# A change to a kernel

A Trainium2 kernel in raw Bass. Each change is traced through the code before it is run; then its result is given, and at the end why.

## The inputs

From the reference program:

~~~python
D_MODEL = 1024
BATCH = 1
SEQ = 512
DEPTH = 2
N_HEADS = 8
Q_LORA = 256
KV_LORA = 128
QK_NOPE = 64
QK_ROPE = 32
QK_DIM = QK_NOPE + QK_ROPE
V_DIM = 64
ATTN_WIDTH = N_HEADS * V_DIM
ROPE_THETA = 10000.0
Q_BLOCK = 128
D_SSM = 512
GROUP_CH = 16
N_GROUPS = D_SSM // GROUP_CH
STATE = 64
DT_MIN = 0.001
DT_MAX = 0.1
D_FF = ((8 * D_MODEL + 3 * 256 - 1) // (3 * 256)) * 256
IN_COLS = Q_LORA + KV_LORA + QK_ROPE + D_SSM + 2 * D_MODEL
EPS = 1e-6
kernel_name = "mla_s5_gated_hybrid_encoder"
_drawn_inputs = setup_inputs
def setup_inputs(seed: int = 0) -> dict:
    key = jax.random.key(seed)
    ks = jax.random.split(key, 32)
    def nrm(k, shape, fan_in):
        return jax.random.normal(k, shape, jnp.float32) * (fan_in ** -0.5)
    def gain(k, shape):
        return 1.0 + 0.02 * jax.random.normal(k, shape, jnp.float32)
    L = DEPTH
    n_idx = jnp.arange(STATE, dtype=jnp.float32)
    lam_re = -0.5 + 0.01 * jax.random.normal(ks[15], (L, 2, N_GROUPS, STATE), jnp.float32)
    lam_im = math.pi * n_idx + 0.01 * jax.random.normal(ks[16], (L, 2, N_GROUPS, STATE), jnp.float32)
    log_dt = jax.random.uniform(ks[17], (L, 2, N_GROUPS), jnp.float32,
                                minval=math.log(DT_MIN), maxval=math.log(DT_MAX))
    return {
        "x": jax.random.normal(ks[0], (BATCH, SEQ, D_MODEL), jnp.float32),
        "norm1_g": gain(ks[1], (L, D_MODEL)),
        "w_in": nrm(ks[2], (L, D_MODEL, IN_COLS), D_MODEL),
        "q_lat_g": gain(ks[3], (L, Q_LORA)),
        "w_uq": nrm(ks[4], (L, Q_LORA, N_HEADS * QK_DIM), Q_LORA),
        "kv_lat_g": gain(ks[5], (L, KV_LORA)),
        "w_uk": nrm(ks[6], (L, KV_LORA, N_HEADS * QK_NOPE), KV_LORA),
        "w_uv": nrm(ks[7], (L, KV_LORA, N_HEADS * V_DIM), KV_LORA),
        "q_norm_g": gain(ks[8], (L, QK_DIM)),
        "k_norm_g": gain(ks[9], (L, QK_DIM)),
        "w_attn_up": nrm(ks[10], (L, ATTN_WIDTH, D_MODEL), ATTN_WIDTH),
        "ssm_lam_re": lam_re,
        "ssm_lam_im": lam_im,
        "ssm_log_dt": log_dt,
        "ssm_b_re": nrm(ks[11], (L, 2, N_GROUPS, STATE, GROUP_CH), 2 * GROUP_CH),
        "ssm_b_im": nrm(ks[12], (L, 2, N_GROUPS, STATE, GROUP_CH), 2 * GROUP_CH),
        "ssm_c_re": nrm(ks[13], (L, 2, N_GROUPS, GROUP_CH, STATE), 2 * STATE),
        "ssm_c_im": nrm(ks[14], (L, 2, N_GROUPS, GROUP_CH, STATE), 2 * STATE),
        "ssm_d": jax.random.normal(ks[18], (L, D_SSM), jnp.float32),
        "w_glu": nrm(ks[19], (L, D_SSM, 2 * D_MODEL), D_SSM),
        "w_o": nrm(ks[20], (L, D_MODEL, D_MODEL), D_MODEL),
        "norm2_g": gain(ks[21], (L, D_MODEL)),
        "w_ffn_gate": nrm(ks[22], (L, D_MODEL, D_FF), D_MODEL),
        "w_ffn_up": nrm(ks[23], (L, D_MODEL, D_FF), D_MODEL),
        "w_ffn_down": nrm(ks[24], (L, D_FF, D_MODEL), D_FF),
    }
def setup_inputs(seed=0):
    import zlib
    import numpy as np
    out = dict(_drawn_inputs(seed))
    spreads = {}
    factors = {'norm1_g': 7.756,
     'q_lat_g': 8.0,
     'kv_lat_g': 8.0,
     'q_norm_g': 8.0,
     'k_norm_g': 8.0,
     'ssm_lam_re': 8.0,
     'ssm_b_re': 3.269,
     'ssm_b_im': 3.287,
     'ssm_c_re': 3.261,
     'ssm_c_im': 3.247,
     'norm2_g': 2.679}
    for name, (base, spread) in spreads.items():
        noise = np.random.default_rng([zlib.crc32(name.encode()), seed]).standard_normal(out[name].shape)
        drawn = base * np.exp(spread * noise) if base else spread * noise
        out[name] = jnp.asarray(drawn.astype(out[name].dtype))
    for name, factor in factors.items():
        out[name] = (out[name] * factor).astype(out[name].dtype)
    return out
~~~

## The kernel

This version passes the check below. Parts that the changes do not touch are left out, as marked.

~~~python
from contextlib import ExitStack
import numpy as np
import concourse.bass as bass
from concourse import mybir
ALU = mybir.AluOpType
ACT = mybir.ActivationFunctionType
AX = mybir.AxisListType
F32 = mybir.dt.float32
F32R = mybir.dt.float32r
P = 128
D_MODEL, SEQ, DEPTH = 1024, 512, 2
HEADS, QK, NOPE, ROPE, VD = 8, 96, 64, 32, 64
Q_LORA, KV_LORA = 256, 128
D_SSM, GCH, STATE = 512, 16, 64
D_FF = ((8 * D_MODEL + 3 * 256 - 1) // (3 * 256)) * 256
EPS = 1e-6
THETA = 10000.0
KT = D_MODEL // P
# ... lines 19 to 33 left out
HC = D_MODEL // 2
# ... lines 35 to 47 left out
HTOK = SEQ // 2
X2, X1, X3, X5, X6, X7, X4 = range(7)
PRODUCTS = {"P2": (0, 0, X2), "P1": (0, 1, X1), "P5": (1, 0, X5), "P6": (1, 1, X6), "P3": (2, 0, X3),
# ... lines 51 to 65 left out
for h in range(len(PARTS)):
    for q in range(first_of(h), last_of(h) + 1):
        for name in ("P2", "P1", "P5", "P4", "P6", "P3", "P7"):
# ... lines 69 to 95 left out
def build(nc, xT, stream, gcols, gqk, grows, dskip, params, cmat, rope, ident_in, out):
    with ExitStack() as ctx:
# ... lines 98 to 101 left out
        X = sb("X", [P, KT, SEQ])
        stage = sb("stage", [P, STAGES, 1024])
# ... lines 104 to 109 left out
        ones = sb("ones", [P, P])
        eps = sb("eps", [P, 1])
# ... lines 112 to 117 left out
        SS = sb("SS", [P, SEQ])
        RS = sb("RS", [P, SEQ])
# ... lines 120 to 185 left out
        S = r.take("S", [P, 2, C8, NCH])
# ... lines 187 to 189 left out
        Yt = SS
# ... lines 191 to 237 left out
        of = RS
# ... lines 239 to 245 left out
        rt = SS[:].rearrange("p (o t h q) -> p o t h q", o=4, t=TT, h=2)
# ... lines 247 to 262 left out
        part_sums = r.take("part_sums", [P, 2, 3, HTOK])
# ... lines 264 to 269 left out
        GX = r.take("GX", [P, 4, SEQ])
        XT = r.take("XT", [P, 2, 4, HTOK])
        r = Region(fast_at)
        XLr = r.take("XLr", [P, 6, 4, HTOK], F32R)
        sq1 = r.take("sq1", [P, 2, SEQ])
        wsum = r.take("wsum", [P, 4, QT])
        stage_more = r.take("stage_more", [P, 2, 1024])
        XH = nc.alloc_sbuf_tensor_at("XH", [P, 7, 4, HTOK], F32R, offset=gates_at)
        XL0 = nc.alloc_sbuf_tensor_at("XL0", [P, 4, HTOK], F32R, offset=gates_at + 7 * 4 * HTOK * 4)
# ... lines 279 to 282 left out
        def xl_of(o):
            return XL0 if o == X2 else XLr[:, o - 1]
# ... lines 285 to 289 left out
        ps = ctx.enter_context(nc.psum_tensor("ps", [P, 8, SEQ], F32))
# ... lines 291 to 306 left out
        stat_ready = sem("stat_ready")
        rms_ready = sem("rms_ready")
        rs_ready = sem("rs_ready")
# ... lines 310 to 373 left out
        xm_ready = sem("xm_ready")
        x2h_ready = sem("x2h_ready")
        x2_ready = sem("x2_ready")
# ... lines 377 to 399 left out
        s34_ready = sem("s34_ready")
        op_hi = [sem(f"op_hi{i}") for i in range(4)]
        op_lo = [sem(f"op_lo{i}") for i in range(4)]
# ... lines 403 to 410 left out
        gx_ready = sem("gx_ready")
        xb_hi = sem("xb_hi")
# ... lines 413 to 426 left out
        def _(sp):
            def raw(n):
                if n >= RAWS:
                    sp.wait_ge(slab_done, RING + n - RAWS + 1)
                sp.dma_start(raw_slab(n), stream[n]).then_inc(raw_loaded[n % RAWS], 16)
            def staged_slab(g):
                if g >= RAW + STAGES:
                    sp.wait_ge(wl_ready, g - STAGES + 1 - RAW)
                i = (g - RAW) % STAGES
                sp.dma_start(stage[:, i, :], stream[g]).then_inc(staged[i], 16)
            def store_cp(b):
                sp.wait_ge(cp_ready, b + 1)
                sp.dma_start(ctd_scr[0, b, :, 0:CPN], CPp[0][:]).then_inc(cp_stored, 16)
            def store_input_map(b):
                sp.wait_ge(inT_ready, 2 * b + 2)
                sp.dma_start(in_scr[0, b], input_map_of(0, b)[:].rearrange("p r c q -> p (r c q)"))\
                    .then_inc(in_stored[b % 2], 16)
            def store_taps(b):
                sp.wait_ge(k_ready, b + 1)
                for q in range(PG):
                    for gi in range(2):
# ... lines 448 to 450 left out
                        sp.dma_start(toep_scr[0, b, :, :, 2 * q + gi, :].rearrange("t c o -> c t o"), shifted)\
                            .then_inc(k_stored[b % 2], 16)
            def store_turns():
                sp.wait_ge(tr_ready, 1)
                for r in range(2):
                    at = CPN + r * C8 * NCH
                    sp.dma_start(ctd_scr[0, :, :, at:at + C8 * NCH].rearrange("b p q -> p b q"),
                                 TRa[0][:, r].rearrange("p (b c) k -> p b (c k)", b=BLOCKS)).then_inc(tr_stored, 16)
            def load_input(b):
                sp.wait_ge(in_stored[b], 16)
                sp.dma_start(InT[b][:].rearrange("p r c q -> p (r c q)"), in_scr[0, b]).then_inc(v_loaded[b], 16)
                sp.wait_ge(u_sent[b], 16)
                sp.dma_start(U[b][:].rearrange("p g k -> p (g k)"),
                             u_scr[b].rearrange("s (c g) k -> (s c) (g k)", g=BG)).then_inc(v_loaded[b], 16)
            def load_output(b):
                sp.wait_ge(cp_stored, 16 * (b + 1))
                sp.wait_ge(tr_stored, 32)
                sp.dma_start(CPTR[b][:], ctd_scr[0, b]).then_inc(ctd_loaded[b], 16)
            def load_taps(b):
                sp.dma_start(Toep[b][:].rearrange("p g o -> p (g o)"),
                             toep_scr[0, b].rearrange("t c g o -> (t c) (g o)")).then_inc(toep_loaded[b], 16)
            sp.dma_start(raw_slab(0)[:, 0:2 * P], stream[0, :, 0:2 * P]).then_inc(first_loaded, 16)
            for k in range(KT):
                sp.dma_start(X[:, k, :], xT[k]).then_inc(x_loaded[k], 16)
                if k == 0:
                    sp.dma_start(raw_slab(0)[:, 2 * P:], stream[0, :, 2 * P:]).then_inc(raw_loaded[0], 16)
                if k == 3:
                    sp.dma_start(par[0][:], params[0]).then_inc(par_loaded, 16)
# ... lines 479 to 481 left out
            for src, dst in ((ident_in, identm[:]), (dskip, dsk[:].rearrange("p a g -> p (a g)")), (rope, csb[:].rearrange("p a t h -> p (a t h)"))):
                sp.dma_start(dst, src).then_inc(const_loaded, 16)
            sp.dma_start(Call[0][:].rearrange("p b r c -> p (b r c)"), cmat[0]).then_inc(call_loaded, 16)
# ... lines 485 to 504 left out
            store_cp(3)
            staged_slab(RAW + 2)
            staged_slab(RAW + 3)
            sp.wait_ge(k_ps, BLOCKS)
            sp.wait_ge(cp_stored, 16 * BLOCKS)
            load_output(1)
            for i in range(2):
                sp.wait_ge(k_stored[i], 256)
            load_taps(1)
            for g in range(RAW + 4, LAST):
                staged_slab(g)
            def fast_slab(z):
# ... lines 517 to 522 stand in the diff
                sp.wait_ge(wl_ready, LAST + z - STAGES + 1 - RAW)
                fast_slab(z)
            sp.wait_ge(slab_done, RING + SLABS * (DEPTH - 1) + S_GLU)
            for z in range(2, 4):
                fast_slab(z)
            for h in range(len(PARTS)):
                for q in range(first_of(h), last_of(h) + 1):
                    for i in range(2):
                        z = pair_slab(q) + i + 4
                        if z < FAST:
                            freed_by_pair(q, i)
                            fast_slab(z)
                for m in range(KT):
                    z = down_slab(h, m) + 4
                    if z < FAST:
                        sp.wait_ge(wl_ready, plain(h, m) + 1 - RAW)
                        fast_slab(z)
            for k in range(KT):
                sp.wait_ge(x_ready, KT * (DEPTH - 1) + k + 1)
                sp.dma_start(out[k], X[:, k, :]).then_inc(stored, 16)
            sp.wait_ge(stored, 16 * KT)
        @block.gpsimd
        def _(pool):
            pool.memset(ones[:], 1.0)
            pool.memset(eps[:], EPS)
# ... lines 548 to 629 left out
            for q in range(FB):
                s = fast_slot(3)
                pool.wait_ge(op_hi[3], q + 1)
                pool.tensor_tensor(wl[:, s, 0:QT], fast_stage(pair_slab(q) + 1)[:, QT:2 * QT],
                                   wh[:, s, 0:QT].bitcast(F32), ALU.subtract).then_inc(op_lo[3], 1)
        @block.scalar
        def _(act):
# ... lines 637 to 644 left out
            def normed_x(l, k):
# ... lines 646 to 649 left out
                copy(xgh[:, k, :], X[:, k, :], scale=gcol[:, GCOLS * l + k:GCOLS * l + k + 1]).then_inc(xh_ready, 1)
            def gain_slab(n):
# ... lines 652 to 656 left out
                for i in range(count):
                    part = raw_slab(n)[:, i * w:(i + 1) * w]
                    last = copy(part, part, scale=gcol[:, first + i:first + i + 1])
                last.then_inc(raw_ready, 1)
            def squared_x(l, k):
# ... lines 662 to 665 left out
                act.activation(sq[:, k % 2, :], X[:, k, :], ACT.Square).then_inc(xsq_ready, 1)
# ... lines 667 to 677 left out
            def trigs(l):
# ... lines 679 to 681 left out
                act.activation(rt_[:, 0, :], sm[:, 1, :], ACT.Exp, scale=float(CHUNK))
# ... lines 683 to 686 left out
            def scaled_gain(l):
                act.wait_ge(gain_loaded, 32 * l + 32)
                copy(gcol2[:, 0:1], gcol2[:, 0:1], scale=SM_SCALE)
# ... lines 690 to 759 left out
            def turned_latents(l, c):
                act.wait_ge(latT_ps, LC * l + c + 1)
                at = GCOLS * l + 2 * KT + c
                copy(latTh[:, c, :], ps[:, LAT_BANK[l][c], :], scale=gcol[:, at:at + 1]).then_inc(latTh_ready, 1)
# ... lines 764 to 785 left out
            for l in range(0, DEPTH):
# ... lines 787 to 802 left out
                act.wait_ge(stat_ready, 2 * l + 1)
                act.activation(RS[:], ps[:, 4, :], ACT.Sqrt, bias=eps[:], scale=1.0 / D_MODEL).then_inc(rms_ready, 1)
# ... lines 805 to 839 left out
                for t in range(TT):
                    copy(LZ[:, t, :], ps[:, 4 + t, 0:LAT], scale=rscol[:, t:t + 1]).then_inc(lat_copied, 1)
# ... lines 842 to 844 left out
                for t in range(TT):
                    act.activation(ps[:, 4 + t, 0:Q_LORA], LZ[:, t, 0:Q_LORA], ACT.Square, accum_out=lst[:, 0, t:t + 1])
                    act.activation(ps[:, 4 + t, Q_LORA:LC * P], LZ[:, t, Q_LORA:LC * P], ACT.Square,
                                   accum_out=lst[:, 1, t:t + 1])
                    act.activation(ps[:, 4 + t, LC * P:LAT], LZ[:, t, LC * P:LAT], ACT.Square,
                                   accum_out=kss[:, t:t + 1])
                act.drain()
                act.activation(lst[:, 0, :], lst[:, 0, :], ACT.Sqrt, bias=eps[:], scale=1.0 / Q_LORA)
                act.activation(lst[:, 1, :], lst[:, 1, :], ACT.Sqrt, bias=eps[:], scale=1.0 / KV_LORA).then_inc(lat_rms, 1)
# ... lines 854 to 937 left out
                def root(first, last):
                    act.wait_ge(qk_ss, PAIRS * l + last)
                    act.activation(ast[:, first:last], ast[:, first:last], ACT.Sqrt, bias=eps[:], scale=1.0 / QK).then_inc(qk_rms, 1)
# ... lines 941 to 949 left out
                def turned(hp, i):
# ... lines 951 to 953 left out
                    copy(qkTh[hp % 2][:, c, :], ps[0:QK, bank, :], scale=gcol2[:, c // 2:c // 2 + 1]).then_inc(qkTh_ready, 1)
# ... lines 955 to 976 left out
                def squared(i):
                    hp, t = i // TT, i % TT
                    act.activation(qks[1][:, t, :], ps[:, qkv_bank(i), 0:QKC], ACT.Square).then_inc(qk_sqa, 1)
                for i in range(3 * TT):
                    raw(i)
                    if i // TT == 1:
                        squared(i)
# ... lines 984 to 994 left out
                for a in range(STEPS + 2):
# ... lines 996 to 1004 left out
                    if a < STEPS:
# ... lines 1006 to 1011 left out
                        act.activation(prob[e][:], ps[:, a % 2, :], ACT.Exp, bias=nmx[:, e:e + 1],
# ... lines 1013 to 1054 left out
                if l + 1 < DEPTH:
                    for i in range(0, KT // 4):
                        for j in range(4):
                            m = 4 * i + j
                            split(l, S_WO + AHEAD + m)
                            act.wait_ge(xm_ready, KT * l + m + 5)
                            act.wait_ge(x2_ready, KT * l + m + 1)
                            copy(xg2h[:, m, :], X[:, m, :], scale=gcol[:, bass.ds(GCOLS * l + KT + m, 1)])
                            act.activation(sq[:, j % 2, :], X[:, m, :], ACT.Square).then_inc(x2h_ready, 1)
                    act.wait_ge(stat_ready, 2 * l + 2)
                    act.activation(RS[:], ps[:, 0, :], ACT.Sqrt, bias=eps[:], scale=1.0 / D_MODEL).then_inc(rms_ready, 1)
# ... lines 1066 to 1095 left out
            def high(i, q):
# ... lines 1097 to 1102 left out
                else:
                    act.wait_ge(prod_done, DONE[q - 1, ("P1", "P6", "P7", "P4")[i]])
# ... lines 1105 to 1115 left out
                    fast_loaded(pair_slab(q) + 1)
                    copy(o[:, 0:QT], fast_stage(pair_slab(q) + 1)[:, QT:2 * QT]).then_inc(op_hi[3], 1)
            def down_high(h, m):
                z, w = down_slab(h, m), 2 * PARTS[h][1] * P
                fast_loaded(z)
                if m < RING:
                    act.wait_ge(prod_done, DONE[last_of(h), ("P1", "P6", "P7", "P4")[m]])
                else:
                    act.wait_ge(slab_done, RING + plain(h, m - RING) + 1)
                copy(wh[:, fast_slot(m), 0:w], fast_stage(z)[:, 0:w]).then_inc(wh_ready, 1)
            def normed_t(j):
# ... lines 1127 to 1132 stand in the diff
                elif m == KT - AHEAD:
                    high(0, 0)
                elif m == KT - AHEAD + 1:
                    high(1, 0)
                if m and m % 2 == 0:
                    normed_t(m // 2 - 1)
                act.wait_ge(xm_ready, KT * l + m + 5)
                if m >= 4:
# ... lines 1141 to 1148 stand in the diff
                else:
# ... lines 1150 to 1155 stand in the diff
                    act.wait_ge(c11_done, q - 1)
                copy(part_sums[:, q % 2, 0, :], ps[:, 4 + q % 2, 0:HTOK]).then_inc(p_copied, 1)
            def five(q):
                act.wait_ge(prod_done, DONE[q, "P5"])
                if q >= 2:
                    act.wait_ge(c22_done, q - 1)
                copy(part_sums[:, q % 2, 1, :], ps[:, 6 + q % 2, 0:HTOK]).then_inc(five_copied, 1)
            def two(q):
                act.wait_ge(prod_done, DONE[q, "P6"])
                if q >= 2:
                    act.wait_ge(c22_done, q - 1)
                copy(part_sums[:, q % 2, 2, :], ps[:, 4 + q % 2, 0:HTOK], scale=-1.0).then_inc(two_copied, 1)
            def corner(q):
# ... lines 1169 to 1171 left out
                copy(tile[:, 1, 0:HTOK], ps[:, 4 + q % 2, 0:HTOK]).then_inc(c21_copied, 1)
            def finished(q):
                i, pair = q // 2, q // 2 - PARTS[part_of(q)][0]
                if q % 2 == 0:
                    act.wait_ge(gn_ready, FB * l + i + 1)
                    act.activation(act_[:, i % 2], act_[:, i % 2], ACT.Silu).then_inc(silu_ready, 1)
                else:
                    act.wait_ge(hid_ready, FB * l + i + 1)
                    copy(hid1h[:, 2 * pair:2 * pair + 2, :], up[:, i % 2]).then_inc(hidh_ready, 1)
            for h in range(len(PARTS)):
                first, last = first_of(h), last_of(h)
# ... lines 1183 to 1191 stand in the diff
                        down_high(h, 0)
                    five(q)
                    if q > first:
# ... lines 1195 to 1200 stand in the diff
                        down_high(h, 1)
                    if q > first:
                        finished(q - 1)
                down_high(h, 2)
                corner(last)
                down_high(h, 3)
                finished(last)
                for m in range(KT):
                    if m < RING:
                        down_high(h, m + RING)
                    elif h + 1 < len(PARTS) and m < RING + 2:
                        high(m - RING, last + 1)
        @block.vector
        def _(dve):
            tt, ts, stt, cp = dve.tensor_tensor, dve.tensor_scalar, dve.scalar_tensor_tensor, dve.tensor_copy
            MUL, ADD, SUB = ALU.mult, ALU.add, ALU.subtract
            def complex_product(o, a, b, t):
# ... lines 1218 to 1222 left out
                tt(o[0], o[0], t[0], SUB)
                return tt(o[1], o[1], t[1], ADD)
            for s, n in ((gate_free, 2), (up_free, 4), (glu_free, 2), (xm_ready, 4), (x2_ready, 2), (ffn_free, 2)):
                dve.sem_inc(s, n)
            tiles_done = 0
            def normed_x(l, k):
                dve.wait_ge(xh_ready, KT * l + k + 1)
                stt(xgl[:, k, :], X[:, k, :], gcol[:, GCOLS * l + k:GCOLS * l + k + 1], xgh[:, k, :].bitcast(F32), MUL, SUB)\
                    .then_inc(xl_ready, 1)
            def summed_x(l, k):
                dve.wait_ge(xsq_ready, KT * l + k + 1)
                if k == 0:
                    cp(SS[:], sq[:, 0, :]).then_inc(xg_ready, 1)
                else:
                    tt(SS[:], SS[:], sq[:, k % 2, :], ADD).then_inc(xg_ready, 1)
# ... lines 1238 to 1240 left out
            def angles(l):
# ... lines 1242 to 1249 left out
                ts(f(15, 2), f(13, 2), 1.0 / TWO_PI, MAGIC, MUL, ADD)
                dve.drain()
                ts(f(15, 2), f(15, 2), MAGIC, None, SUB)
                dve.drain()
                for c in (PI_A, PI_B, PI_C):
                    stt(f(13, 2), f(15, 2), -c, f(13, 2), MUL, ADD)
# ... lines 1256 to 1262 left out
                ts(f(5, 2), f(5, 2), TWO_PI / 4, None, ADD).then_inc(ang_ready, 1)
            def scales(l):
# ... lines 1265 to 1273 left out
                ts(f(19), f(17), 1.0, None, SUB)
                tt(f(20), f(20), f(21), ADD)
                dve.drain()
                dve.reciprocal(f(20), f(20))
# ... lines 1278 to 1282 left out
                tt(f(22), f(22), f(23), ADD)
                tt(f(24), f(24), f(25), SUB)
# ... lines 1285 to 1315 left out
            def input_powers(l, b, part):
                sh = [P, C8, CHUNK, GCH]
                cols = slice(C8 * b, C8 * b + C8)
# ... lines 1319 to 1332 left out
                else:
                    tt(o[0], o[0], t[0], SUB)
                    tt(o[1], o[1], t[1], ADD).then_inc(bpi_ready, 1)
# ... lines 1336 to 1361 left out
            def output_powers(l, b, part):
                cols = slice(C8 * b, C8 * b + C8)
# ... lines 1364 to 1375 left out
                else:
# ... lines 1377 to 1383 left out
                    tt(c0, c0, work[l][:, 0, :], SUB)
                    stt(c1, c1, -1.0, work[l][:, 1, :], MUL, SUB).then_inc(cp_ready, 1)
                dve.drain()
            def direct_taps(l, b):
# ... lines 1388 to 1394 left out
                tt(direct, direct, ps[:, 2:4, 0:GCH], ADD)
                dve.drain()
                tt(direct, direct, KD[:], ADD).then_inc(k_ready, 1)
# ... lines 1398 to 1424 left out
            for l in range(0, DEPTH):
# ... lines 1426 to 1440 left out
                dve.wait_ge(rms_ready, 2 * l + 1)
                dve.reciprocal(RS[:], RS[:]).then_inc(rs_ready, 1)
                dve.drain()
                for j in range(4):
# ... lines 1445 to 1447 left out
                    tt(uT[j % 2][:].rearrange("p s k -> p k s"), ps[:, j, :].rearrange("p (k s) -> p k s", s=CHUNK),
                       RS[:].rearrange("p (k s) -> p k s", s=CHUNK), MUL).then_inc(u_taken, 1)
# ... lines 1450 to 1460 left out
                def gate(g):
                    dve.wait_ge(slab_done, RING + SLABS * l + S_GATE + g + 1)
                    tt(gates[:, g, :], ps[:, gate_bank(l, g), :], RS[:], MUL).then_inc(gate_free, 1)
                def latents():
                    dve.wait_ge(lat_rms, l + 1)
                    dve.reciprocal(lst[:], lst[:])
# ... lines 1467 to 1477 left out
                    tt(KR[:, :, 0:HALF], krt[:, 0, :, :], krt[:, 1, :, :], SUB)
                    tt(KR[:, :, HALF:ROPE], krt[:, 2, :, :], krt[:, 3, :, :], ADD)
# ... lines 1480 to 1482 left out
                def states(b):
# ... lines 1484 to 1497 left out
                    tt(RV[:, 0, :], RV[:, 0, :], RT[:, 0, :], ADD)
                    tt(RV[:, 1, :], RV[:, 1, :], RT[:, 1, :], SUB)
                    dve.drain()
                    for r in range(2):
                        dve.tensor_tensor_scan(RT[:, r, :], dec[:].rearrange("p c k -> p (c k)"), RV[:, r, :], 0.0, MUL, ADD)
# ... lines 1503 to 1516 left out
                    for r, op in ((0, SUB), (1, ADD)):
# ... lines 1518 to 1522 left out
                def turned_latents(c):
                    dve.wait_ge(latTh_ready, LC * l + c + 1)
                    at = GCOLS * l + 2 * KT + c
                    stt(latTl[:, c, :], ps[:, LAT_BANK[l][c], :], gcol[:, at:at + 1], latTh[:, c, :].bitcast(F32), MUL, SUB)\
                        .then_inc(latT_ready, 1)
                def remainder(n):
# ... lines 1529 to 1531 left out
                    tt(wl[:, s, :], stage[:, (n - RAW) % STAGES, :], wh[:, s, :].bitcast(F32), SUB).then_inc(wl_ready, 1)
# ... lines 1533 to 1615 left out
                def sums(hp):
# ... lines 1617 to 1619 left out
                    dve.tensor_reduce(ast[:, hp, 0, :], q[:, :, 0:2 * QK].rearrange("p t (h q) -> p t h q", h=2),
                                      AX.X, ADD)
                    dve.tensor_reduce(ast[:, hp, 1, :], q[:, :, 2 * QK:QKC].rearrange("p t (h q) -> p t h q", h=2),
                                      AX.X, ADD)
                    dve.drain()
                    k2 = ast[:, hp, 1, :].rearrange("p (t h) -> p t h", h=2)
                    tt(k2, k2, kss[:, :, None].broadcast_to([P, TT, 2]), ADD).then_inc(qk_ss, 1)
                def inverse(first, last):
                    dve.wait_ge(qk_rms, 3 * l + first + 1)
                    dve.reciprocal(ast[:, first:last], ast[:, first:last]).then_inc(qk_inv, 1)
# ... lines 1630 to 1636 left out
                def turned(hp, i):
# ... lines 1638 to 1640 left out
                    stt(qkTl[hp % 2][:, c, :], ps[0:QK, bank, :], gcol2[:, c // 2:c // 2 + 1],
                        qkTh[hp % 2][:, c, :].bitcast(F32), MUL, SUB).then_inc(qkT_ready, 1)
                def added(hp, h):
                    n = PAIRS * l + hp
                    half = slice(h * VD, (h + 1) * VD)
# ... lines 1646 to 1648 left out
                    tt(of[half, :], ps[half, 4 + h, :], oth[half, :], ADD).then_inc(o_added, 1)
# ... lines 1650 to 1653 left out
                def output(hp):
                    dve.wait_ge(oh_ready, PAIRS * l + hp + 1)
                    tt(oTl[:, hp, :], of[:], oTh[:, hp, :].bitcast(F32), SUB).then_inc(o_ready, 1)
# ... lines 1657 to 1666 left out
                for a in range(STEPS + 2):
                    hp, u = a // UNITS, a % UNITS
                    at = STEPS * l + a
                    if a < STEPS:
                        e = a % DEEP
                        dve.wait_ge(score_ps, at + 1)
                        dve.reduce_max(nmx[:, e:e + 1], ps[:, a % 2, :], AX.X, negate=True).then_inc(max_ready, 1)
# ... lines 1674 to 1681 left out
                    if a and u == 0:
                        dve.wait_ge(exp_ready, at)
                        dve.reciprocal(prc[:, (hp - 1) % 2, :], psm[:, (hp - 1) % 2, :]).then_inc(prc_ready, 1)
                    if 2 <= a < STEPS + 2:
                        v = a - 2
                        o = (slice(None), v // 2 % 2, slice(None), slice(v % 2 * P, (v % 2 + 1) * P))
                        dve.wait_ge(pTh_ready, at - 1)
                        tt(pTl[o], ps[:, 2 + v % 2, :].rearrange("p (t q) -> p t q", q=P),
                           pTh[o].bitcast(F32), SUB).then_inc(pT_ready, 1)
# ... lines 1691 to 1696 left out
                def gelu_split(i):
                    dve.wait_ge(gelu_ready, BLOCKS * l + i + 1)
                    tt(gyl[:, i, :], gel[:, i % 2, :], gyh[:, i, :].bitcast(F32), SUB).then_inc(gy_ready, 1)
# ... lines 1700 to 1708 left out
                for i in range(0, KT // 4):
                    for j in range(4):
# ... lines 1711 to 1718 left out
                        tt(mx, mx, gates[:, m, :], ADD)
# ... lines 1720 to 1722 left out
                        tt(mixl[:, m, :], mx, mixh[:, m, :].bitcast(F32), SUB).then_inc(mix_ready, 1)
                if l + 1 < DEPTH:
                    dve.memset(SS[:], 0.0)
                    for i in range(0, KT // 4):
                        for j in range(4):
                            m = 4 * i + j
                            dve.wait_ge(slab_done, RING + SLABS * l + S_WO + 1 + m)
                            tt(X[:, m, :], X[:, m, :], ps[:, j, :], ADD).then_inc(xm_ready, 1)
                            dve.drain()
                            dve.wait_ge(x2h_ready, KT * l + m + 1)
                            stt(xg2l[:, m, :], X[:, m, :], gcol[:, bass.ds(GCOLS * l + KT + m, 1)], xg2h[:, m, :].bitcast(F32), MUL, SUB)
                            tt(SS[:], SS[:], sq[:, j % 2, :], ADD).then_inc(x2_ready, 1)
                    dve.wait_ge(rms_ready, 2 * l + 2)
                    dve.reciprocal(RS[:], RS[:]).then_inc(rs_ready, 1)
                    dve.drain()
                    for h, (first, count) in enumerate(HALVES):
                        for k in range(count):
# ... lines 1740 to 1742 left out
                            tt(act1[:, b, :], ps[:, 4 + 2 * b, :], RS[:], MUL).then_inc(gn_ready, 1)
                            dve.wait_ge(slab_done, RING + SLABS * l + S_HALF[h] + 2 * k + 2)
                            tt(act2[:], ps[:, 5 + 2 * b, :], RS[:], MUL).then_inc(ffn_free, 1)
# ... lines 1746 to 1750 left out
                            tt(hidl[:, k, :], hid[:, b, :], hidh[:, k, :].bitcast(F32), SUB).then_inc(hidl_ready, 1)
                            if l + 1 < DEPTH:
                                prepare(l + 1, (count + KT) * h + k)
                        for m in range(KT):
# ... lines 1755 to 1759 left out
                            last = tt(X[:, m, :], X[:, m, :], ps[:, m % 2, :], ADD)
# ... lines 1761 to 1768 left out
            def sums_first(q):
                a, b = fast_stage(pair_slab(q)), fast_stage(pair_slab(q) + 1)
                fast_loaded(pair_slab(q))
                fast_loaded(pair_slab(q) + 1)
                dve.drain()
                tt(wsum[:, 0, :], b[:, 0:QT], b[:, QT:2 * QT], ADD)
                dve.drain()
                tt(wsum[:, 1, :], wsum[:, 0, :], a[:, QT:2 * QT], ADD).then_inc(s12_ready, 1)
            def sums_last(q):
                a, b = fast_stage(pair_slab(q)), fast_stage(pair_slab(q) + 1)
                tt(wsum[:, 3, :], a[:, QT:2 * QT], b[:, 0:QT], ADD)
                dve.drain()
                tt(wsum[:, 2, :], wsum[:, 1, :], a[:, 0:QT], ADD).then_inc(s34_ready, 1)
            def low(i, q):
                s = fast_slot(i)
                source = (fast_stage(pair_slab(q)), wsum[:, 0:2, :].rearrange("p i c -> p (i c)"),
                          wsum[:, 2:4, :].rearrange("p i c -> p (i c)"))[i]
                dve.wait_ge(op_hi[i], q + 1)
                tt(wl[:, s, :], source, wh[:, s, :].bitcast(F32), SUB).then_inc(op_lo[i], 1)
            def down_low(h, m):
                s, w = fast_slot(m), 2 * PARTS[h][1] * P
                dve.wait_ge(wh_ready, plain(h, m) + 1 - RAW)
                tt(wl[:, s, 0:w], fast_stage(down_slab(h, m))[:, 0:w], wh[:, s, 0:w].bitcast(F32), SUB).then_inc(wl_ready, 1)
            def normed_t(j):
# ... lines 1793 to 1829 stand in the diff
                dve.wait_ge(p_copied, q + 1)
                dve.wait_ge(prod_done, DONE[q, "P2"])
                tt(tile_of(q)[:, 0, 0:HTOK], ps[:, 2 + q % 2, 0:HTOK], part_sums[:, q % 2, 0, :], SUB).then_inc(c11_done, 1)
            def other_sums(q):
                dve.wait_ge(prod_done, DONE[q, "P3"])
                dve.wait_ge(two_copied, q + 1)
                tt(tile_of(q)[:, 0, HTOK:SEQ], part_sums[:, q % 2, 2, :], ps[:, 6 + q % 2, 0:HTOK], SUB)
                dve.wait_ge(prod_done, DONE[q, "P7"])
                dve.wait_ge(five_copied, q + 1)
                tt(tile_of(q)[:, 1, HTOK:SEQ], part_sums[:, q % 2, 1, :], ps[:, 4 + q % 2, 0:HTOK], ADD).then_inc(c22_done, 1)
            def scaled(q):
                i = q // 2
                dve.wait_ge(c21_copied, q + 1)
                dve.drain()
                if q % 2 == 0:
                    tt(act_[:, i % 2], act_[:, i % 2], RS[:, None, :].broadcast_to([P, 2, SEQ]), MUL).then_inc(gn_ready, 1)
                else:
                    dve.wait_ge(silu_ready, FB * l + i + 1)
                    tt(up[:, i % 2], up[:, i % 2], act_[:, i % 2], MUL).then_inc(hid_ready, 1)
            def rest(q):
                i, pair = q // 2, q // 2 - PARTS[part_of(q)][0]
                dve.wait_ge(hidh_ready, FB * l + i + 1)
                tt(hid1l[:, 2 * pair:2 * pair + 2, :], up[:, i % 2], hid1h[:, 2 * pair:2 * pair + 2, :].bitcast(F32), SUB)\
                    .then_inc(hidl_ready, 1)
            for h in range(len(PARTS)):
                first, last = first_of(h), last_of(h)
                for q in range(first, last + 1):
                    if q > first:
                        other_sums(q - 1)
                    low(2, q)
# ... lines 1860 to 1868 stand in the diff
                    else:
                        down_low(h, 0)
                    if q > first:
                        scaled(q - 1)
                    if q < last:
# ... lines 1874 to 1879 stand in the diff
                down_low(h, 2)
                scaled(last)
                down_low(h, 3)
                rest(last)
                for m in range(KT):
                    if h + 1 < len(PARTS) and m == RING:
                        sums_first(last + 1)
                    dve.wait_ge(slab_done, RING + plain(h, m) + 1)
                    tt(scaled_down[:, m % 2, :], ps[:, m % 2, :], RS[:], MUL).then_inc(down_read, 1)
                    dve.drain()
                    added = tt(X[:, m, :], X[:, m, :], scaled_down[:, m % 2, :], ADD)
# ... lines 1891 to 1894 left out
                    elif h + 1 < len(PARTS):
                        if m == RING:
                            low(0, last + 1)
                            sums_last(last + 1)
# ... lines 1899 to 1902 left out
        def _(pe):
# ... lines 1904 to 1918 left out
            def taps(l, b):
# ... lines 1920 to 1923 left out
                for d in range(2):
                    for r in range(2):
                        for q in range(PG):
                            for gi in range(2):
                                h = slice(gi * STATE, (gi + 1) * STATE)
# ... lines 1929 to 1945 left out
            for l in range(0, DEPTH):
# ... lines 1947 to 1951 left out
                def projected(o, n, k, start, stop):
                    if l == 0 and n < RAW:
                        return pe.matmul(o, raw_slab(n)[:, k * P:(k + 1) * P], X[:, k, :], start=start, stop=stop)
                    return products(o, weight(l, n, k * P, P), (xgh[:, k, :], xgl[:, k, :]), start, stop)
                for j in range(4):
# ... lines 1957 to 1971 left out
                    if j == 1:
                        pe.wait_ge(xg_ready, KT * l + KT)
                        pe.wait_ge(const_set, 1)
                        pe.matmul(ps[:, 4, :], ones[:], SS[:], start=True, stop=True).then_inc(stat_ready, 1)
                pe.wait_ge(rs_ready, 2 * l + 1)
                pe.wait_ge(const_loaded, 48)
                pe.wait_ge(u_taken, 4 * l + 1)
                for t in range(TT):
                    last = pe.transpose(ps[:, 0, t * P:(t + 1) * P], RS[:, t * P:(t + 1) * P], ident)
                last.then_inc(rcol_ps, 1)
                pe.wait_ge(rms_ready, 2 * l + 1)
                for j in range(4):
                    ready(S_LAT + j)
                    for t in range(TT):
                        tok = slice(t * P, (t + 1) * P)
                        for c in range(2):
                            k = 2 * j + c
                            if l == 0:
                                last = pe.matmul(ps[:, 4 + t, 0:LAT], X[:, k, tok],
# ... lines 1991 to 2023 left out
                def outputs(b):
# ... lines 2025 to 2035 left out
                    for q in range(PG):
                        for d in range(2):
                            at = (1 - d) * GCH
                            for r in range(2):
                                for gi in range(2):
                                    h = slice(gi * STATE, (gi + 1) * STATE)
# ... lines 2042 to 2122 left out
                def qkv_tile(hp, t):
# ... lines 2124 to 2136 left out
                    tok = slice(t * P, (t + 1) * P)
# ... lines 2138 to 2169 left out
                for a in range(STEPS + 4):
# ... lines 2171 to 2173 left out
                    if a < STEPS:
                        h, tok = u // TT, slice((u % TT) * P, (u % TT + 1) * P)
# ... lines 2176 to 2215 left out
                    if a >= 5 and a % 2:
                        m = (a - 5) // 2
                        pair, h, tok = m // 4, m % 4 // 2, slice(m % 2 * 2 * P, (m % 2 + 1) * 2 * P)
# ... lines 2219 to 2262 left out
                for j in range(2):
                    ready(S_WO + j)
                    pe.wait_ge(xm_ready, KT * l + j + 1)
# ... lines 2266 to 2269 left out
                for j in range(2, KT):
                    ready(S_WO + j)
                    pe.wait_ge(xm_ready, KT * l + j + 1)
# ... lines 2273 to 2275 left out
                if l + 1 < DEPTH:
                    for h, (first, count) in enumerate(HALVES):
                        for b in range(count):
                            for j in range(2):
# ... lines 2280 to 2282 left out
                                for k in range(KT):
                                    if n == S_FFN:
                                        pe.wait_ge(x2_ready, KT * l + k + 3)
# ... lines 2286 to 2288 left out
                                if n == S_FFN:
                                    pe.matmul(ps[:, 0, :], ones[:], SS[:], start=True, stop=True).then_inc(stat_ready, 1)
                            if l + 1 < DEPTH:
                                prepare(l + 1, (count + KT) * h + b)
                        for m in range(KT):
                            if h == 0 and m == 0:
                                pe.wait_ge(rms_ready, 2 * l + 2)
# ... lines 2296 to 2315 left out
            def steps(q, name, ks):
                i, half, o = PRODUCTS[name]
                bank = {"P2": 2, "P5": 6, "P3": 6}.get(name, 4) + q % 2
                s = fast_slot(i)
                for k in ks:
                    if q == 0:
                        pe.wait_ge(xt_ready if o in (X4, X5, X6, X7) else xb_ready, k + 1)
                    at = slice(half * QT + k * P, half * QT + (k + 1) * P)
                    last = products(ps[:, bank, 0:HTOK], (wh[:, s, at], wl[:, s, at]), (XH[:, o, k, :], xl_of(o)[:, k, :]),
                                    k == 0 and name in ("P2", "P1", "P5"),
                                    k == 3, name not in ("P2", "P1", "P5"))
                return last
            def opening(q, name):
                pe.wait_ge(op_lo[PRODUCTS[name][0]], q + 1)
                if q >= 2 and name == "P2":
                    pe.wait_ge(c11_done, q - 1)
                elif q >= 2 and name == "P1":
                    pe.wait_ge(c21_copied, q - 1)
                elif q >= 2 and name == "P5":
                    pe.wait_ge(c22_done, q - 1)
            def corner(q):
                pe.wait_ge(op_lo[3], q + 1)
                pe.wait_ge(c22_done, q + 1)
                steps(q, "P4", range(4)).then_inc(prod_done, 1)
            def down_steps(h, m, ks):
                count, s = 2 * PARTS[h][1], fast_slot(m)
                if 0 in ks:
                    pe.wait_ge(wl_ready, plain(h, m) + 1 - RAW)
                    if KT * h + m >= 2:
                        pe.wait_ge(down_read, KT * h + m - 1)
                for k in ks:
                    pe.wait_ge(hidl_ready, FB * l + PARTS[h][0] + k // 2 + 1)
                    last = products(ps[:, m % 2, :], (wh[:, s, k * P:(k + 1) * P], wl[:, s, k * P:(k + 1) * P]),
                                    (hid1h[:, k, :], hid1l[:, k, :]), k == 0, k == count - 1)
                return last
            l = DEPTH - 1
            for h in range(len(PARTS)):
                first, last = first_of(h), last_of(h)
# ... lines 2354 to 2369 stand in the diff
                            steps(q, name, range(4)).then_inc(prod_done, 1)
                    if q > first:
# ... lines 2372 to 2377 stand in the diff
                    pe.wait_ge(two_copied, q + 1)
                    steps(q, "P7", range(4)).then_inc(prod_done, 1)
                if h == 0:
                    pe.wait_ge(rms_ready, 2 * l + 2)
                down_steps(h, 0, range(2))
                corner(last)
                down_steps(h, 0, range(2, count - 2))
                down_steps(h, 1, range(count - 2))
                for m in range(2):
                    down_steps(h, m, range(count - 2, count)).then_inc(slab_done, 1)
                for m in range(2, KT):
                    down_steps(h, m, range(count)).then_inc(slab_done, 1)
def lay_out(x, norm1_g, w_in, q_lat_g, w_uq, kv_lat_g, w_uk, w_uv, q_norm_g, k_norm_g,
# ... lines 2391 to 2401 left out
    w_u = w_in[:, :, LAT:LAT + D_SSM].reshape(L, D_MODEL, BLOCKS, BG, GCH).transpose(0, 1, 2, 4, 3)
    put(S_U, 4, cols(w_u.reshape(L, D_MODEL, D_SSM), P))
# ... lines 2404 to 2409 left out
    w_glu = w_glu.reshape(L, BLOCKS, BG, GCH, 2 * D_MODEL).transpose(0, 1, 3, 2, 4).reshape(L, D_SSM, 2 * D_MODEL)
    glu = np.concatenate([cols(w_glu[:, :, :D_MODEL], P), cols(w_glu[:, :, D_MODEL:], P)], -1)
# ... lines 2412 to 2419 left out
    for q in range(FB):
        w = gate_up[-1, :, q % 2].reshape(FB, P, KT, P)
        one, other = w[q // 2 * 2], w[q // 2 * 2 + 1]
        blocks = (one[:, 1::2], one[:, 0::2], other[:, 0::2], other[:, 1::2])
# ... lines 2424 to 2434 left out
    gqk = np.concatenate([rows[:, :, :NOPE], np.ones((L, 2, ROPE), np.float32)], -1).transpose(0, 2, 1)
# ... lines 2436 to 2453 left out
def kernel(**inputs):
# ... lines 2455 to 2466 left out
    return r.results[0]["out_x"].reshape(D_MODEL, SEQ).T.reshape(1, SEQ, D_MODEL)
~~~

## The check

Each version is built for the chip and then run in the instruction-level simulator with its race detector on. The run must end, and the outputs must be finite and agree with the reference within bounds. A version can fail by a data race, a semaphore race, a deadlock, NaN or inf, wrong values, a read of memory that it has not written, or a refusal by the build. The simulator fills memory that was never written with NaN and refuses most reads of bytes that still belong to an earlier tile.

## Change 1, to the kernel above

~~~diff
--- before.py
+++ after.py
@@ -517,6 +517,7 @@
                 sp.dma_start(fast_stage(z), stream[LAST + z]).then_inc(fast_staged[z % 4], 16)
             def freed_by_pair(q, i):
                 sp.wait_ge(s34_ready, q + 1)
+                sp.wait_ge(op_lo[0], q + 1)
                 if i:
                     sp.wait_ge(op_lo[3], q + 1)
             for z in range(2):
@@ -1127,6 +1128,9 @@
                 act.wait_ge(xt_sum, j + 1)
                 copy(XH[:, X5:X4 + 1, j, :], XT[:, j % 2]).then_inc(xt_hi, 1)
             l = DEPTH - 1
+            def squared(m):
+                act.wait_ge(x2_ready, KT * l + m + 1)
+                act.activation(sq1[:, m % 2, :], X[:, m, :], ACT.Square).then_inc(x2h_ready, 1)
             for m in range(KT):
                 if m < KT - AHEAD:
                     split(l, S_WO + AHEAD + m)
@@ -1141,8 +1145,8 @@
                     act.wait_ge(xt_ready, m // 2 - 1)
                 copy(GX[:, m % 4, :], X[:, m, :], scale=gcol[:, GCOLS * l + KT + m:GCOLS * l + KT + m + 1])\
                     .then_inc(gx_ready, 1)
-                act.wait_ge(x2_ready, KT * l + m + 1)
-                act.activation(sq1[:, m % 2, :], X[:, m, :], ACT.Square).then_inc(x2h_ready, 1)
+                if m < KT - 1:
+                    squared(m)
                 act.drain()
                 if m % 2 == 0:
                     copy(XH[:, X1, m // 2, :], GX[:, m % 4, 0:HTOK], scale=-1.0).then_inc(xb_hi, 1)
@@ -1150,6 +1154,7 @@
                     copy(XH[:, X2, m // 2, :], GX[:, m % 4, 0:HTOK])
                     copy(XH[:, X3, m // 2, :], GX[:, m % 4, HTOK:SEQ], scale=-1.0).then_inc(xb_hi, 1)
             normed_t(KT // 2 - 1)
+            squared(KT - 1)
             def first_copied(q):
                 act.wait_ge(prod_done, DONE[q, "P1"])
                 if q >= 2:
@@ -1183,9 +1188,6 @@
                 for q in range(first, last + 1):
                     high(2, q)
                     first_copied(q)
-                    if q == 0:
-                        act.wait_ge(stat_ready, 2 * l + 2)
-                        act.activation(RS[:], ps[:, 0, :], ACT.Sqrt, bias=eps[:], scale=1.0 / D_MODEL).then_inc(rms_ready, 1)
                     if q < last:
                         high(0, q + 1)
                     else:
@@ -1195,6 +1197,9 @@
                         corner(q - 1)
                     high(3, q)
                     two(q)
+                    if q == 0:
+                        act.wait_ge(stat_ready, 2 * l + 2)
+                        act.activation(RS[:], ps[:, 0, :], ACT.Sqrt, bias=eps[:], scale=1.0 / D_MODEL).then_inc(rms_ready, 1)
                     if q < last:
                         high(1, q + 1)
                     else:
@@ -1793,37 +1798,44 @@
                 dve.wait_ge(xt_hi, j + 1)
                 tt(XLr[:, X5 - 1:X4, j, :], XT[:, j % 2], XH[:, X5:X4 + 1, j, :].bitcast(F32), SUB).then_inc(xt_ready, 1)
             l = DEPTH - 1
+            def square_added(m):
+                dve.wait_ge(x2h_ready, KT * l + m + 1)
+                tt(SS[:], SS[:], sq1[:, m % 2, :], ADD).then_inc(x2_ready, 1)
             dve.memset(SS[:], 0.0)
             for m in range(KT):
+                if m == 4:
+                    sums_first(0)
+                if m == 5:
+                    sums_last(0)
                 if m == KT - 2:
-                    sums_first(0)
                     low(0, 0)
                 if m == KT - 1:
-                    sums_last(0)
                     low(1, 0)
                 dve.wait_ge(slab_done, RING + SLABS * l + S_WO + 1 + m)
                 tt(X[:, m, :], X[:, m, :], ps[:, m % 4, :], ADD).then_inc(xm_ready, 1)
                 dve.drain()
                 if m and m % 2 == 0:
                     normed_t(m // 2 - 1)
-                dve.wait_ge(x2h_ready, KT * l + m + 1)
-                tt(SS[:], SS[:], sq1[:, m % 2, :], ADD).then_inc(x2_ready, 1)
-                if m % 2:
-                    j, e, o = m // 2, (m - 1) % 4, m % 4
-                    one, two = slice(0, HTOK), slice(HTOK, SEQ)
-                    xt = XT[:, j % 2]
-                    dve.wait_ge(gx_ready, m + 1)
+                if m < KT - 1:
+                    square_added(m)
+                j, e, o = m // 2, m // 2 * 2 % 4, m // 2 * 2 % 4 + 1
+                one, two = slice(0, HTOK), slice(HTOK, SEQ)
+                xt = XT[:, j % 2]
+                dve.wait_ge(gx_ready, m + 1)
+                if m % 2 == 0:
                     tt(xt[:, X5 - X5, :], GX[:, e, two], GX[:, e, one], SUB)
+                    dve.wait_ge(xb_hi, 2 * j + 1)
+                    stt(xl_of(X1)[:, j, :], GX[:, e, one], -1.0, XH[:, X1, j, :].bitcast(F32), MUL, SUB)
+                else:
                     tt(xt[:, X7 - X5, :], GX[:, e, two], GX[:, o, two], SUB)
-                    dve.drain()
                     tt(xt[:, X6 - X5, :], GX[:, o, two], xt[:, X5 - X5, :], SUB)
                     dve.drain()
                     tt(xt[:, X4 - X5, :], GX[:, o, one], xt[:, X6 - X5, :], SUB).then_inc(xt_sum, 1)
                     dve.wait_ge(xb_hi, 2 * j + 2)
-                    stt(xl_of(X1)[:, j, :], GX[:, e, one], -1.0, XH[:, X1, j, :].bitcast(F32), MUL, SUB)
                     tt(xl_of(X2)[:, j, :], GX[:, o, one], XH[:, X2, j, :].bitcast(F32), SUB)
                     stt(xl_of(X3)[:, j, :], GX[:, o, two], -1.0, XH[:, X3, j, :].bitcast(F32), MUL, SUB).then_inc(xb_ready, 1)
             normed_t(KT // 2 - 1)
+            square_added(KT - 1)
             def tile_of(q):
                 return (act_, up)[q % 2][:, q // 2 % 2]
             def first_sum(q):
@@ -1860,9 +1872,6 @@
                     if q < last:
                         sums_first(q + 1)
                     first_sum(q)
-                    if q == 0:
-                        dve.wait_ge(rms_ready, 2 * l + 2)
-                        dve.reciprocal(RS[:], RS[:]).then_inc(rs_ready, 1)
                     if q < last:
                         low(0, q + 1)
                         sums_last(q + 1)
@@ -1874,6 +1883,9 @@
                         low(1, q + 1)
                     else:
                         down_low(h, 1)
+                    if q == 0:
+                        dve.wait_ge(rms_ready, 2 * l + 2)
+                        dve.reciprocal(RS[:], RS[:]).then_inc(rs_ready, 1)
                     if q > first and q % 2 == 0:
                         rest(q - 1)
                 other_sums(last)
@@ -2354,16 +2366,13 @@
                 count = 2 * PARTS[h][1]
                 for q in range(first, last + 1):
                     if q == 0:
-                        pe.wait_ge(xm_ready, KT * l + 4 + KT)
-                        for k in range(3):
-                            for name in ("P2", "P1", "P5"):
-                                if k == 0:
-                                    opening(q, name)
-                                steps(q, name, (k,))
+                        for name in ("P1", "P5", "P2"):
+                            if name == "P2":
+                                pe.wait_ge(xm_ready, KT * l + 3 + KT)
+                            opening(q, name)
+                            steps(q, name, range(3))
                         for name in ("P2", "P1", "P5"):
                             steps(q, name, (3,)).then_inc(prod_done, 1)
-                        pe.wait_ge(x2_ready, KT * l + KT + 2)
-                        pe.matmul(ps[:, 0, :], ones[:], SS[:], start=True, stop=True).then_inc(stat_ready, 1)
                     else:
                         for name in ("P2", "P1", "P5"):
                             opening(q, name)
@@ -2372,6 +2381,9 @@
                         corner(q - 1)
                     pe.wait_ge(p_copied, q + 1)
                     steps(q, "P6", range(4)).then_inc(prod_done, 1)
+                    if q == 0:
+                        pe.wait_ge(x2_ready, KT * l + KT + 2)
+                        pe.matmul(ps[:, 0, :], ones[:], SS[:], start=True, stop=True).then_inc(stat_ready, 1)
                     pe.wait_ge(five_copied, q + 1)
                     pe.wait_ge(op_lo[2], q + 1)
                     steps(q, "P3", range(4)).then_inc(prod_done, 1)
~~~

### Trace

1. The diff, in order:
 - SP `freed_by_pair`: adds `op_lo[0] >= q+1`.
 - ACT: the square becomes `squared(m)`, called in the loop for m<7; `squared(7)` follows `normed_t(3)`. It touches sq1, X, x2_ready and x2h_ready.
 - ACT: the root into RS from bank 0 moves from after `first_copied(0)` to after `two(0)`.
 - DVE: `square_added` is split out the same way; `sums_first(0)` moves from m=6 to m=4 and `sums_last(0)` from m=7 to m=5. The XT/XL work splits between even and odd m, with one drain removed.
 - DVE: the RS reciprocal moves after `low(1, 1)`.
 - PE: the opening for q=0 runs P1, P5, P2 with three k each. The xm_ready wait sits only before P2 and becomes `KT*l + 3 + KT`.
 - PE: the stat matmul on bank 0 moves after P6.

2. Stage slabs freed too early? `sums_last(0)` raises s34_ready at m=5, while `low(0, 0)` at m=6 still reads `fast_stage(pair_slab(0))`. The new wait on op_lo[0] orders the reload after that read, and `low` itself waited for op_hi[0], so ACT's read is covered too. Slab 1 keeps its op_lo[3] wait. For later q, `low(0, q + 1)` precedes `sums_last(q + 1)`, so the extra wait is met anyway.

3. Can DVE stall at m=4? `sums_first(0)` needs fast slabs 0 and 1. SP loads slab 1 after `wl_ready >= LAST + 1 - STAGES + 1 - RAW`, meaning plain slab LAST-STAGES+1 has been split. With DVE held at m=4, X adds 0..3 are done, so ACT finishes iteration 3 and runs its m=4 split, slab S_WO+AHEAD+4, before waiting for the m=4 xm_ready. The remainders are not in this DVE loop, so another queue makes them.
 The condition is 8-STAGES+1 <= AHEAD+4, if the plain stream ends with the eight W_o slabs. The constants are left out. The old code bounds AHEAD: ACT's `high(1, 0)` at m=9-AHEAD used sums made by DVE at m=6, which suggests AHEAD<=3; `low(0, 0)` at m=6 needed `high(0, 0)` at m=8-AHEAD, so AHEAD>=2. Two stage slots plus `stage_more` would make the four fast slots, suggesting STAGES=2. Then AHEAD=3 is just enough (S_WO+7 is split at ACT m=4), and AHEAD=2 would deadlock. The printed lines do not decide it; this remains a residual risk.

4. wsum written at m=4: is the region free? XLr and sq1 of the same region are already written at m=0 and 1, and by m=4 slab_done has shown W_o column 3, which follows the mix. For q=0, no earlier wsum contents are awaited by anyone. Nothing printed conflicts.

5. Squares. x2_ready starts at 2, so for l=1 it is 10 before m=0. `squared(0)` needs 9, `squared(2)` needs 11 (square 0 added), `squared(7)` needs 16 (squares 0..5 added), which frees sq1[1]. DVE reaches `square_added(7)` after `normed_t(3)`; ACT reaches `squared(7)` after its own `normed_t(3)`, which waits for xt_sum=4 from DVE m=7. The order agrees on both sides. X[:,7] has no writer between. SS additions have a drain between them, because each next m drains after the X add.

6. XT and the removed drain. At m=2j, xt[0] is written from GX[e], behind gx_ready 2j+1. At m=2j+1, X6 reads xt[0]; the `dve.drain()` after the X add of that odd m lies between. X4 reads X6 behind the remaining drain. The Trainium skill's VectorE page says same-engine read-after-write is unsafe without separation; both pairs have it.
 Reuse: j=2 writes XT[0] at m=4 instead of m=5. DVE `normed_t(0)` ran at m=2 and waited for xt_hi 1, so ACT's read is past; the `dve.drain()` after the X add of m=3 lies behind it, so DVE's own read is past too.
 Indices: m=0 gives e=0; m=5 gives e=0, o=1; m=7 gives e=2, o=3. These match the old formulas.

7. The low parts. X1 is read at even m after `xb_hi >= 2j+1`, which ACT's even copy supplies. X2 and X3 wait for 2j+2. xb_ready still follows all three, on the last instruction of the odd trip. GX reuse: ACT at m=4 waits xt_ready>=1, raised at m=2 after DVE finished m=0,1 reads. Closed.

8. PE opening, banks. P1 uses bank 4, P5 bank 6, P2 bank 2. The W_o results use banks m%4, so 0..3. P2's bank was last read at m=6, and xm_ready after that add is 4+8+7=19=`8+3+8`. P1 and P5 lose the xm_ready wait; banks 4 and 6 belonged to work before the mix, which PE already waited for through W_o inputs. No same-bank access remains with m=7, which is bank 3. Each group's start is in its own bank, so the PSUM page's zero-region rule clears nothing of another group.

9. PE order against producers. `opening(0, P1)` waits op_lo[0], raised at DVE m=6; P1 k=2 needs xb_ready 3 (m=5). P5 needs op_lo[1] (m=7) and xt_ready 3 (m=6). All eight W_o products are already on the PE queue before these waits, so slab_done keeps arriving. The k=3 pass still increments prod_done in the order P2, P1, P5, matching DONE.

10. The moved statistics. PE: P6, then `x2_ready >= KT*l+KT+2`=18, all eight squares, then bank 0, whose last X read was m=4. ACT: `two(0)` waits P6, then stat_ready, then the root. DVE: `low(1, 1)` needs ACT's `high(1, 1)`, which comes after the root; the reciprocal then finds rms_ready. ACT needs nothing from that reciprocal before `scaled(0)`. PE's P3 and P7 wait on copies already issued by ACT or following without RS. There is no cycle.
 First RS use is `scaled(0)` during q=1, behind DVE's own reciprocal and a drain. Down products on bank 0 wait rms_ready.

11. Weighing. Buffer reuse, drains, banks and counts all close. The riskiest new access is DVE's read of fast slabs 0 and 1 at m=4; it is ordered by `fast_loaded`, and it ends only if ACT's m=4 split suffices, which fits AHEAD=3. If a failure comes, it is a deadlock there. The added op_lo[0] wait shows the early sums' hazard is covered. The forecast is a pass.

Verdict before the run: it passes the check (chance of passing: 76 in 100).

### Result

The version passed the check. It also gave the right result on a Trainium2 chip.

## Why change 1 passed

A near version failed with a data race:

~~~text
RaceCondition: Single-core race (core 0)
WRITE(stage) without proper synchronization with prior op READ(stage) which is Activation instruction #908, but this WRITE is only synchronized with Activation instructions through #907. The current op is SDMA packets on HWDGE queue of SP (qSPDynamicHW) engines 0,1,2,3,4,5,6,7,8,9,10,11,12,13,14,15 (#214 on engine 0).
Prior Instruction I-3264 : ACT Activation wait:S[fast_staged0]>=16 out=[dt.float32r@wh_set+2048:[[4096, 128], [1, 1024]]] in=[dt.float32@stage_set:[[2048, 128], [1, 1024]], 0, 1, 0] func=ActivationFunctionType.Copy  update:S[op_hi0]++1
[cut]
~~~

From that version to this one:

~~~diff
--- before.py
+++ after.py
@@ -518,4 +518,5 @@
             def freed_by_pair(q, i):
                 sp.wait_ge(s34_ready, q + 1)
+                sp.wait_ge(op_lo[0], q + 1)
                 if i:
                     sp.wait_ge(op_lo[3], q + 1)
~~~

The early sums are the easiest place to break. `freed_by_pair(0, 0)` lets SP reload slot 0 of `stage` with slab 4. In the old kernel `s34_ready` sufficed: `low(0, 0)` ran at m=6, ahead of `sums_last(0)` at m=7 on the same queue, and `low` opens with `dve.wait_ge(op_hi[i], q + 1)`, so the count implied that both the copy in `high(0, 0)` and the subtraction had read the slab. This change raises `s34_ready` at m=5, before `low(0, 0)`, so the count no longer covers either reader.

The added `sp.wait_ge(op_lo[0], q + 1)` covers them: `op_lo[0]` rises on `low(0, 0)`, which itself waited for `op_hi[0]`. For later pairs `low(0, q + 1)` still precedes `sums_last(q + 1)`, so the new wait adds no order there.

The near version differs in that line alone. Its message names ACT I-3264 reading `stage_set` with `wait:S[fast_staged0]>=16` and `update:S[op_hi0]++1`, which is the copy of `high(0, 0)`, against a write of `stage` on the SP queue, likely `fast_slab(4)`. The rule, from code and message, is that a reload must be ordered after every compute reader of the slot, here by a wait on its count or on one that implies its completion, as `op_lo[0]` does for ACT's copy. The passing version has also given the right result on the chip; the near version on a chip is not run.

The trace in hindsight. Step 2 decided it: it saw `s34_ready` rise at m=5 before `low(0, 0)` at m=6, and closed both the ACT and the DVE read with the new `op_lo[0]` wait.

Step 3 rested on left-out constants and on a guess about which queue makes the remainders. The message's row of 2048 elements for `stage_set`, at 1024 per slot, confirms STAGES=2, and the pass settles that DVE does not deadlock at m=4. Steps 4 and 8 took the earlier users of the region and of banks 4 and 6 partly from left-out lines; the pass shows no race there.

To carry over. When an instruction that raises a buffer-free semaphore is moved earlier on its queue, list every reader whose completion that count used to imply, and check that the reload is still ordered after each of them.
